# A change to a kernel

A Trainium2 kernel in raw Bass. Each change is traced through the code before it is run; then its result is given, and at the end why.

## The inputs

From the reference program:

~~~python
D_MODEL = 2048
BATCH = 1
SEQ = 256
DEPTH = 1
RET_HEADS = 8
RET_DK = 128
RET_DV = 256
RET_CHUNK = 128
ROPE_BASE = 10000.0
SWA_Q_HEADS = 16
SWA_KV_HEADS = 4
SWA_HEAD_DIM = 64
SWA_WINDOW = 128
SWA_BLOCK = 128
D_FF = 5632
CONV_WIDTH = 3
RMS_EPS = 1e-6
RET_QK_W = RET_HEADS * RET_DK
RET_V_W = RET_HEADS * RET_DV
SWA_Q_W = SWA_Q_HEADS * SWA_HEAD_DIM
SWA_KV_W = SWA_KV_HEADS * SWA_HEAD_DIM
IN_WIDTHS = (RET_QK_W, RET_QK_W, RET_V_W, RET_V_W, SWA_Q_W, SWA_KV_W, SWA_KV_W, D_MODEL, D_MODEL)
IN_WIDTH = sum(IN_WIDTHS)
IN_SPLITS = tuple(int(s) for s in np.cumsum(IN_WIDTHS)[:-1])
kernel_name = "hybrid_retention_swa_sink_convffn"
_drawn_inputs = setup_inputs
def setup_inputs(seed: int = 0) -> dict:
    key = jax.random.key(seed)
    ks = jax.random.split(key, 16)
    f = jnp.float32
    L = DEPTH
    def nrm(k, shape, scale):
        return jax.random.normal(k, shape, f) * scale
    return {
        "x": jax.random.normal(ks[0], (BATCH, SEQ, D_MODEL), f),
        "g_pre_mix": 1.0 + nrm(ks[1], (L, D_MODEL), 0.02),
        "w_in": nrm(ks[2], (L, D_MODEL, IN_WIDTH), D_MODEL ** -0.5),
        "w_ret_o": nrm(ks[3], (L, RET_V_W, D_MODEL), RET_V_W ** -0.5),
        "w_swa_o": nrm(ks[4], (L, SWA_Q_W, D_MODEL), SWA_Q_W ** -0.5),
        "w_out": nrm(ks[5], (L, D_MODEL, D_MODEL), D_MODEL ** -0.5),
        "swa_sinks": nrm(ks[6], (L, SWA_Q_HEADS), 0.5),
        "g_post_mix": 1.0 + nrm(ks[7], (L, D_MODEL), 0.02),
        "g_pre_ffn": 1.0 + nrm(ks[8], (L, D_MODEL), 0.02),
        "w_up": nrm(ks[9], (L, D_MODEL, 2 * D_FF), D_MODEL ** -0.5),
        "conv_w": nrm(ks[10], (L, CONV_WIDTH, 2 * D_FF), CONV_WIDTH ** -0.5),
        "conv_b": nrm(ks[11], (L, 2 * D_FF), 0.01),
        "w_down": nrm(ks[12], (L, D_FF, D_MODEL), D_FF ** -0.5),
        "g_post_ffn": 1.0 + nrm(ks[13], (L, D_MODEL), 0.02),
    }
def setup_inputs(seed=0):
    import zlib
    import numpy as np
    out = dict(_drawn_inputs(seed))
    spreads = {}
    factors = {'swa_sinks': 5.094,
     'g_post_mix': 3.433,
     'g_pre_ffn': 3.452,
     'conv_b': 6.883,
     'g_post_ffn': 4.806}
    for name, (base, spread) in spreads.items():
        noise = np.random.default_rng([zlib.crc32(name.encode()), seed]).standard_normal(out[name].shape)
        drawn = base * np.exp(spread * noise) if base else spread * noise
        out[name] = __import__('jax').numpy.asarray(drawn.astype(out[name].dtype))
    for name, factor in factors.items():
        out[name] = (out[name] * factor).astype(out[name].dtype)
    return out
~~~

## The kernel

This version passes the check below. Parts that the changes do not touch are left out, as marked.

~~~python
from contextlib import ExitStack
import numpy as np
import concourse.bass as bass
from concourse import mybir
ALU = mybir.AluOpType
ACT = mybir.ActivationFunctionType
AX = mybir.AxisListType
F32 = mybir.dt.float32
F32R = mybir.dt.float32r
I32 = mybir.dt.int32
P = 128
D_MODEL = 2048
SEQ = 256
TT = SEQ // P
KT = D_MODEL // P
RET_HEADS, RET_DK, RET_DV = 8, 128, 256
SWA_HEADS, SWA_KV, SWA_DH, WINDOW = 16, 4, 64, 128
D_FF = 5632
EPS = 1e-6
NB = 512
CHUNK = 2048
HALF = CHUNK // 2
RAW_SLOTS = 4
HALF_SLOTS = 4
SK_AT = 0
SV_AT = SK_AT + SWA_KV * SWA_DH
RQ_AT = SV_AT + SWA_KV * SWA_DH
RK_AT = RQ_AT + RET_HEADS * RET_DK
RV_AT = RK_AT + RET_HEADS * RET_DK
SQ_AT = RV_AT + RET_HEADS * RET_DV
RG_AT = SQ_AT + SWA_HEADS * SWA_DH
GR_AT = RG_AT + RET_HEADS * RET_DV
GS_AT = GR_AT + D_MODEL
PROJ_W = GS_AT + D_MODEL
PROJ_BLOCKS = PROJ_W // NB
G_MERGE = PROJ_BLOCKS
G_OUT = G_MERGE + 6
G_UP = G_OUT + 4
UP_GROUPS = D_FF // 256
G_DOWN = G_UP + UP_GROUPS
DOWN_GROUPS = D_FF // (4 * P)
GROUPS = G_DOWN + DOWN_GROUPS
H_MERGE, H_OUT, H_UP, H_DOWN = (8 * g for g in (G_MERGE, G_OUT, G_UP, G_DOWN))
FF_TILES = D_FF // P
FILL_H = 0
FILL_SWA = FILL_H + KT // 2
FILL_RET = FILL_SWA + 4
FILL_MIX = FILL_RET + KT // 2
FILL_H2 = FILL_MIX + KT // 2
VECTOR_PIECES = (((0, 1024), (1024, 1024)), ((0, 256), (256, 512), (1536, 512)))
POOL_PIECES = ((768, 256), (1024, 256), (1280, 256))
VECTOR_X2 = ((0, 0, 256), (1, 0, 256), (0, 256, 256), (1, 256, 256), (0, 512, 512), (1, 512, 512),
             (1, 1536, 512))
POOL_X2 = ((0, 2), (1, 2), (0, 3))
MASKED = -3.0e38
RSQRT_MAGIC = float(0x5F3759DF - (3 << 23) - (1 << 31))
def fill_bank(f):
    return 4 + f % 4
def build(nc, weights, x, x_t, g_pre, g_ffn, g_post_mix, g_post_ffn, sinks, conv, ident, decay, rope, band, out):
    with ExitStack() as ctx:
        base = (nc.sbuf_base + 31) // 32 * 32
        def place(name, shape, dt, at):
            return nc.alloc_sbuf_tensor_at(name, shape, dt, offset=base + at)
        def sem(name):
            return ctx.enter_context(nc.semaphore(name))
        RAW_AT = 0
        HI_AT = RAW_AT + RAW_SLOTS * CHUNK * 4
        LO_AT = HI_AT + HALF_SLOTS * HALF * 4
        XT_AT = LO_AT + HALF_SLOTS * HALF * 4
        NAT0_AT = XT_AT + KT * 2 * SEQ * 4
        NAT1_AT = NAT0_AT + PROJ_W * 4
        X_AT = NAT1_AT + PROJ_W * 4
        SMALL_AT = X_AT + TT * D_MODEL * 4
        raw = place("raw", [P, RAW_SLOTS, CHUNK], F32, RAW_AT)
        w_hi = place("w_hi", [P, HALF_SLOTS, HALF], F32R, HI_AT)
        w_lo = place("w_lo", [P, HALF_SLOTS, HALF], F32R, LO_AT)
        xt = place("xt", [P, KT, 2, SEQ], F32R, XT_AT)
        nat = place("nat", [P, TT, PROJ_W], F32, NAT0_AT)
        x_t_in = place("x_t_in", [P, KT, SEQ], F32, NAT0_AT + GR_AT * 4)
        x_in = place("x_in", [P, TT, D_MODEL], F32, X_AT)
        decay_sb = place("decay_sb", [P, RET_HEADS, 2 * P], F32, X_AT)
        rope_sb = place("rope_sb", [P, 2, 2, TT, 64], F32, X_AT + 8192)
        qk_rot = place("qk_rot", [P, 2, TT, P], F32, X_AT + 10240)
        swa_qk = place("swa_qk", [P, 2, TT, P], F32, X_AT + 12288)
        swa_qk_t = place("swa_qk_t", [P, 2, SEQ], F32, X_AT + 14336)
# ... lines 86 to 107 left out
        def tile(name, shape):
            at, size = small[0], 4 * int(np.prod(shape[1:]))
            small[0] += (size + 31) // 32 * 32
            return place(name, shape, F32, at)
# ... lines 112 to 130 left out
        swa_den = tile("swa_den", [P, 4])
        swa_rden = tile("swa_rden", [P, 4])
        out_ss = tile("out_ss", [P, TT, 4])
        tot_ss = tile("tot_ss", [P, TT])
        out_rms = tile("out_rms", [P, TT])
        x2_ss = tile("x2_ss", [P, TT])
        x2_rms = tile("x2_rms", [P, TT])
        down_ss = tile("down_ss", [P, TT, 4])
        rs_v = tile("rs_v", [P, RET_HEADS * TT])
        rs_y = tile("rs_y", [P, TT])
        rs_t = tile("rs_t", [P, RET_HEADS * TT])
        diag = place("diag", [P, TT, P], F32, NAT0_AT + RG_AT * 4 - 2048)
        ps = ctx.enter_context(nc.psum_tensor("ps", [P, 8, NB], F32))
        x_t_landed = [sem(f"x_t_landed{i}") for i in range(8)]
        x_landed = [sem(f"x_landed{i}") for i in range(4)]
        quarter_landed = [sem(f"quarter_landed{i}") for i in range(4)]
        quarter_hi = sem("quarter_hi")
        quarter_lo = sem("quarter_lo")
        first_landed = [sem(f"first_landed{i}") for i in range(8)]
        small_landed = [sem(f"small_landed{i}") for i in range(5)]
        tables_landed = [sem(f"tables_landed{i}") for i in range(3)]
        x_again_landed = sem("x_again_landed")
        gain_mix_landed = sem("gain_mix_landed")
        gain_ffn_landed = sem("gain_ffn_landed")
        raw_landed = [sem(f"raw_landed{i}") for i in range(RAW_SLOTS)]
        hi_ready = sem("hi_ready")
        lo_ready = sem("lo_ready")
        weights_used = sem("weights_used")
        fill_done = sem("fill_done")
        fill_hi = sem("fill_hi")
        fill_lo = sem("fill_lo")
        order = sem("order")
        ones_ready = sem("ones_ready")
        x_squared = sem("x_squared")
        x_rms_ready = sem("x_rms_ready")
        z_free = sem("z_free")
        pool_order = sem("pool_order")
        qk_rotated = sem("qk_rotated")
        swa_staged = sem("swa_staged")
        ret_t_done = sem("ret_t_done")
        ret_t_copied = sem("ret_t_copied")
        ret_s_done = sem("ret_s_done")
        ret_masked = sem("ret_masked")
        ret_av_done = sem("ret_av_done")
        ret_out = sem("ret_out")
        swa_t_done = sem("swa_t_done")
        swa_t_copied = sem("swa_t_copied")
        swa_s_done = sem("swa_s_done")
        swa_max = sem("swa_max")
        swa_exp = sem("swa_exp")
        swa_pt_done = sem("swa_pt_done")
        swa_pt_copied = sem("swa_pt_copied")
        swa_av_done = sem("swa_av_done")
        swa_out = sem("swa_out")
        gate_tanh = sem("gate_tanh")
        ret_gated = sem("ret_gated")
        swa_gate_tanh = sem("swa_gate_tanh")
        swa_merged = sem("swa_merged")
        mixed_ready = sem("mixed_ready")
        out_tile0 = sem("out_tile0")
        last_used = sem("last_used")
        out_squared = sem("out_squared")
        x2_ready = sem("x2_ready")
        x2_scaled = sem("x2_scaled")
        x2_pool_ready = sem("x2_pool_ready")
        x2_squared = sem("x2_squared")
        diag_ready = sem("diag_ready")
# ... lines 198 to 218 left out
        def pair(f):
            if f < FILL_SWA:
                return x_t_in[:, 2 * f:2 * f + 2, :]
            return ps[:, fill_bank(f), :].rearrange("p (q t) -> p q t", q=2)
        def fill_tile(f):
            return 2 * f if f < FILL_SWA else 2 * (f - FILL_H2)
        def mix_view(kt, n, part):
            at = (kt % 8) * 2 * SEQ
            v = mix_t[:, kt // 8, at:at + n * 2 * SEQ].rearrange("p (q l t) -> p q l t", q=n, l=2)
            return v[:, :, part, :]
        def fill_target(f, part):
            if FILL_MIX <= f < FILL_H2:
                return mix_view((f - FILL_MIX) * 2, 2, part)
            target, start = ((xt, FILL_H) if f < FILL_SWA else (swa_xt, FILL_SWA) if f < FILL_RET
                             else (xt, FILL_RET) if f < FILL_MIX else (xt, FILL_H2))
            b = (f - start) * 2
            return target[:, b:b + 2, part, :]
        def half_slot(k, part):
            return (w_hi, w_lo)[part][:, k % HALF_SLOTS, :]
        def last_slot(k, part):
            if k < HALF_SLOTS:
                return half_slot(k, part)
            at = 4 * (k - HALF_SLOTS) + 2 * part
            return xt[:, at:at + 2].rearrange("p q l t -> p (q l t)")
        block = ctx.enter_context(nc.Block())
        @block.sync
        def _(sp):
            wv = weights.rearrange("(g j) p n -> g j p n", j=RAW_SLOTS)
            for k in range(8):
# ... lines 248 to 250 left out
                if k < 2:
                    for q in range(2 * k, 2 * k + 2):
                        cols = slice(q * NB, (q + 1) * NB)
                        sp.dma_start(raw[:, 0, cols], wv[0, 0][:, cols]).then_inc(quarter_landed[q], 16)
                else:
                    sp.dma_start(raw[:, k // 2, part], wv[0, k // 2][:, part]).then_inc(first_landed[k], 16)
            xv = x.rearrange("(t p) n -> p t n", p=P)
# ... lines 258 to 275 left out
        def _(pool):
# ... lines 277 to 286 left out
            def rotate(s):
                lo = qk[:, :, :, bass.ds(RET_DK * s, 64)]
                hi = qk[:, :, :, bass.ds(RET_DK * s + 64, 64)]
                for n, (half, table) in enumerate(((lo, 0), (hi, 1), (lo, 1), (hi, 0))):
                    last = pool.tensor_tensor(rot_tmp[:, n], half, rope_sb[:, table], ALU.mult)
                last.then_inc(pool_order, 1)
                pool.wait_ge(pool_order, s + 1)
                pool.tensor_tensor(qk_rot[:, :, :, 0:64], rot_tmp[:, 0], rot_tmp[:, 1], ALU.subtract)
                pool.tensor_tensor(qk_rot[:, :, :, 64:128], rot_tmp[:, 2], rot_tmp[:, 3], ALU.add)\
                    .then_inc(qk_rotated, 1)
            def stage(s, kv, with_k):
                last = pool.tensor_copy(swa_qk[:, 0], nat[:, :, bass.ds(SQ_AT + P * s, P)])
                for a in range(2 * with_k):
                    last = pool.tensor_copy(swa_qk[:, 1, :, 64 * a:64 * a + 64],
                                            nat[:, :, bass.ds(SK_AT + SWA_DH * kv, SWA_DH)])
                last.then_inc(swa_staged, 1)
            def heads(i, first):
                for u in range(2):
                    s = 2 * i + u
                    if not (first and u == 0):
                        pool.wait_ge(ret_t_done, s)
                        pool.wait_ge(qk_rotated, s)
                    rotate(s)
                    if first:
                        pool.wait_ge(z_free, 11 + u)
                    if not (first and u == 0):
                        pool.wait_ge(swa_t_done, s)
                    stage(s, i, u == 0)
# ... lines 315 to 322 left out
            pool.wait_ge(x_again_landed, 16)
            for n, (t, c) in enumerate(POOL_X2):
                cols = slice(c * NB, (c + 1) * NB)
                pool.wait_ge(x2_scaled, n + 1)
                pool.tensor_tensor(x2[:, t, cols], nat[:, t, GS_AT:PROJ_W][:, cols],
                                   nat[:, t, RG_AT:GR_AT][:, cols], ALU.add).then_inc(x2_pool_ready, 1)
            pool.wait_ge(fill_done, FILL_H2 + 8 - FILL_SWA)
            pool.dma_start(gain_ffn[:], g_post_ffn).then_inc(gain_ffn_landed, 16)
            pool.wait_ge(rms_copied, 1)
            def scale_group():
                pool.tensor_tensor(up_pad[:, :, 2:SEQ + 2], up_lo[:], x2_rms_b[:], ALU.mult)\
                    .then_inc(up_scaled, 1)
# ... lines 335 to 339 left out
                scale_group()
            for n, (c, n_cols) in enumerate(POOL_PIECES):
                cols = slice(c, c + n_cols)
                pool.wait_ge(piece_scaled, n + 1)
                pool.tensor_tensor(y_out[:, 1, cols], y_out[:, 1, cols], x2[:, 1, cols], ALU.add)\
                    .then_inc(pool_result, 1)
        @block.scalar
        def _(act):
            def split_hi(g, k, slot=half_slot):
                if isinstance(g, int) and g == 0:
                    act.wait_ge(first_landed[k], 16)
                elif k % 2 == 0:
                    act.wait_ge(raw_landed[k // 2], 16 * g)
                if not (isinstance(g, int) and (8 * g + k < HALF_SLOTS or slot is last_slot and k >= HALF_SLOTS)):
                    act.wait_ge(weights_used, 8 * g + k - (HALF_SLOTS - 1))
                nc.scalar.activation(slot(k, 0),
                                     raw[:, k // 2, (k % 2) * HALF:(k % 2 + 1) * HALF],
                                     ACT.Copy).then_inc(hi_ready, 1)
            def high(f, scale=1.0, gain=None):
                if f < FILL_SWA:
                    act.wait_ge(x_t_landed[f], 16)
                else:
                    act.wait_ge(fill_done, f - FILL_SWA + 1)
                if gain is None:
                    nc.scalar.activation(fill_target(f, 0), pair(f), ACT.Copy, scale=scale)\
                        .then_inc(fill_hi, 1)
                    return
                kt = fill_tile(f)
                for q in range(2):
                    last = nc.scalar.activation(fill_target(f, 0)[:, q, :], pair(f)[:, q, :], ACT.Copy,
                                                scale=gain[:, kt + q:kt + q + 1])
                last.then_inc(fill_hi, 1)
            def evict(m, bank):
                act.wait_ge(weights_used, 8 * m + 8)
                for t in range(TT):
                    last = nc.scalar.activation(nat[:, t, bass.ds(NB * m, NB)], ps[:, bank + t, :],
                                                ACT.Copy, scale=x_rms[:, t:t + 1])
                last.then_inc(z_free, 1)
            act.dma_start(g_pre_sb[:], g_pre).then_inc(small_landed[0], 16)
            act.wait_ge(ones_ready, 1)
            nc.scalar.activation(swa_m[:], ones[:, 0:4], ACT.Copy).then_inc(z_free, 1)
            act.wait_ge(small_landed[0], 16)
            for k in range(2):
                high(FILL_H + k, gain=g_pre_sb)
                for q in range(2):
                    act.wait_ge(quarter_landed[2 * k + q], 16)
                    nc.scalar.activation(w_hi[:, k, q * NB:(q + 1) * NB],
                                         raw[:, 0, (2 * k + q) * NB:(2 * k + q + 1) * NB], ACT.Copy)\
                        .then_inc(hi_ready if q else quarter_hi, 1)
            for k in range(2, 8):
                high(FILL_H + k, gain=g_pre_sb)
                split_hi(0, k)
            for k in range(8):
                split_hi(1, k)
                if k % 2 == 1:
                    cols = slice(k // 2 * NB, (k // 2 + 1) * NB)
                    act.wait_ge(x_landed[k // 2], 16)
                    nc.scalar.activation(nat[:, 1, GS_AT:PROJ_W][:, cols], x_in[:, 1, cols], ACT.Square,
                                         accum_out=x_ss[:, 1, k // 2:k // 2 + 1]).then_inc(x_squared, 1)
            split_hi(2, 0)
            act.wait_ge(x_rms_ready, 1)
            evict(0, 0)
            for k in range(1, 8):
# ... lines 403 to 460 left out
            for n in range(4):
                for k in range(12):
                    split_hi(G_MERGE + (12 * n + k) // 8, (12 * n + k) % 8)
                    if n == 0:
# ... lines 465 to 467 left out
                        if 3 <= k <= 6:
                            high(FILL_RET + 2 * (k - 3))
                            high(FILL_RET + 2 * (k - 3) + 1)
                    elif k in (5, 6):
                        high(FILL_MIX + 2 * (n - 1) + k - 5, scale=0.5)
                    if k == 6:
# ... lines 474 to 476 left out
            def take_root(count, t=0, n=TT):
                act.wait_ge(tot_ready, count)
                nc.scalar.activation(root[:, t:t + n], tot_ss[:, t:t + n], ACT.Sqrt, bias=eps_sb[:], scale=1.0 / D_MODEL)\
                    .then_inc(root_ready, 1)
            def squares(t, nb, bank):
                nc.scalar.activation(nat[:, t, GR_AT + NB * nb:GR_AT + NB * (nb + 1)], ps[:, bank + t, :],
                                     ACT.Square, accum_out=out_ss[:, t, nb:nb + 1]).then_inc(out_squared, 1)
            for p_ in range(2):
                for k in range(16):
                    split_hi(G_OUT + 2 * p_ + k // 8, k % 8)
                    if p_ == 0 and k in (5, 6):
                        high(FILL_MIX + 6 + k - 5, scale=0.5)
                    if p_ == 1 and k == 1:
                        nc.scalar.activation(load_table[:], eps_sb[:], ACT.Sqrt)
                    if p_ == 1 and k == 3:
                        act.wait_ge(weights_used, H_OUT + 16)
                        for nb, bank in ((0, 2), (1, 4)):
                            for t in range(TT):
                                squares(t, nb, bank)
            for k in range(2):
                split_hi(G_UP, k)
            act.wait_ge(weights_used, H_UP - 2)
            for t in range(TT):
                squares(t, 2, 0)
            split_hi(G_UP, 2)
            act.wait_ge(out_tile0, 1)
            squares(0, 3, 2)
            act.wait_ge(weights_used, H_UP)
            squares(1, 3, 2)
            take_root(1)
            split_hi(G_UP, 3)
            act.wait_ge(out_rms_ready, 1)
            for t, c in POOL_X2:
                part = nat[:, t, GS_AT + NB * c:GS_AT + NB * (c + 1)]
                nc.scalar.activation(part, part, ACT.Copy, scale=out_rms[:, t:t + 1]).then_inc(x2_scaled, 1)
            act.wait_ge(small_landed[2], 16)
            for k in range(8):
                high(FILL_H2 + k, gain=g_ffn_sb)
                if k in (5, 7):
                    split_hi(G_UP, 4 + k // 7)
            act.wait_ge(x2_ready, len(VECTOR_X2))
            act.wait_ge(x2_pool_ready, len(POOL_X2))
            for t in range(TT):
                nc.scalar.activation(nat[:, t, GS_AT:PROJ_W], x2[:, t, :], ACT.Square,
                                     accum_out=x2_ss[:, t:t + 1]).then_inc(x2_squared, 1)
            for k in (6, 7):
                split_hi(G_UP, k)
            def up_tile(i, f):
                return 2 * i + f if f < 2 else FF_TILES + 2 * i + f - 2
            def up_group_out(i, k, bank):
                if k == 3:
                    act.wait_ge(weights_used, H_UP + 8 * i + 8)
                    nc.scalar.activation(up_lo[:], ps[:, bank:bank + 4, SEQ:2 * SEQ], ACT.Copy)\
                        .then_inc(up_low, 1)
                if k == 6:
                    act.wait_ge(up_scaled, i + 1)
                    for f in range(4):
                        c = conv_sb[:, bass.ds(up_tile(i, f), 1), :]
                        last = nc.scalar.activation(conv_o[:, f, :], up_pad[:, f, 0:SEQ], ACT.Identity,
                                                    scale=c[:, 0, 0:1], bias=c[:, 0, 3:4])
                    last.then_inc(tap0, 1)
                if k == 7:
                    act.wait_ge(taps, i + 1)
                    nc.scalar.activation(gelu_o[:], conv_o[:, 2:4, :], ACT.Gelu_apprx_tanh)\
                        .then_inc(gelu, 1)
            act.wait_ge(small_landed[4], 16)
            for k in range(8):
                split_hi(G_UP + 1, k)
                if k == 5:
                    act.wait_ge(rms_spread, 1)
# ... lines 547 to 556 left out
            def stage_hi(i, par):
                nc.scalar.activation(y_split[:, par, :, 0, :], y_t[:, bass.ds(4 * i, 4), :], ACT.Copy)\
                    .then_inc(y_hi, 1)
# ... lines 560 to 580 left out
                split_hi(G_DOWN + 10, k, last_slot)
            for t in range(TT):
                for nb in range(4):
                    act.wait_ge(last_used, 8 * t + 2 * nb + 2)
                    nc.scalar.activation(raw[:, nb, t * NB:(t + 1) * NB], ps[:, 2 * nb + t, :], ACT.Square,
                                         accum_out=down_ss[:, t, nb:nb + 1]).then_inc(down_squared, 1)
                take_root(2 + t, t, 1)
            act.wait_ge(out_rms_ready, 3)
            for c, n_cols in POOL_PIECES:
                cols = slice(c, c + n_cols)
                nc.scalar.activation(y_out[:, 1, cols], y_out[:, 1, cols], ACT.Copy,
                                     scale=out_rms[:, 1:2]).then_inc(piece_scaled, 1)
            for n, (c, n_cols) in enumerate(POOL_PIECES):
                cols = slice(c, c + n_cols)
                act.wait_ge(pool_result, n + 1)
                act.dma_start(out.rearrange("(t p) n -> p t n", p=P)[:, 1, cols], y_out[:, 1, cols])\
                    .then_inc(pool_stored, 16)
        @block.vector
        def _(dve):
            chain = [0]
            def link(ins):
                ins.then_inc(order, 1)
                chain[0] = chain[0] + 1
                dve.wait_ge(order, chain[0])
            def split_lo(g, k, slot=half_slot):
                dve.wait_ge(hi_ready, 8 * g + k + 1)
                nc.vector.tensor_tensor(slot(k, 1),
                                        raw[:, k // 2, (k % 2) * HALF:(k % 2 + 1) * HALF],
                                        slot(k, 0).bitcast(F32), ALU.subtract)\
                    .then_inc(lo_ready, 1)
            def low(f, scale=1.0, gain=None):
                dve.wait_ge(fill_hi, f + 1)
                hi = fill_target(f, 0).bitcast(F32)
                if gain is None:
                    nc.vector.scalar_tensor_tensor(out=fill_target(f, 1), in0=pair(f), scalar=scale, in1=hi,
                                                   op0=ALU.mult, op1=ALU.subtract).then_inc(fill_lo, 1)
                    return
                kt = fill_tile(f)
                for q in range(2):
                    last = nc.vector.scalar_tensor_tensor(
                        out=fill_target(f, 1)[:, q, :], in0=pair(f)[:, q, :],
                        scalar=gain[:, kt + q:kt + q + 1], in1=hi[:, q, :],
                        op0=ALU.mult, op1=ALU.subtract)
                last.then_inc(fill_lo, 1)
            def rsqrt(y, ss, n, width, signal=None):
                v, t = rs_v[:, 0:n], rs_t[:, 0:n]
                link(nc.vector.tensor_scalar(v, ss, 1.0 / width, EPS, ALU.mult, ALU.add))
                link(nc.vector.tensor_scalar(y.bitcast(I32), v.bitcast(I32), -0.5, RSQRT_MAGIC,
                                             ALU.mult, ALU.add))
                for n_, scale in enumerate((64.0, 16.0, 4.0)):
                    link(nc.vector.scalar_tensor_tensor(out=t, in0=y, scalar=scale, in1=y,
                                                        op0=ALU.mult, op1=ALU.mult))
                    link(nc.vector.tensor_tensor(t, t, v, ALU.mult))
                    last = nc.vector.scalar_tensor_tensor(out=y, in0=t, scalar=-3.0, in1=y,
                                                          op0=ALU.add, op1=ALU.mult)
                    if n_ < 2 or signal is None:
                        link(last)
                    else:
                        last.then_inc(signal[0], 1)
                        dve.wait_ge(*signal)
            def rms_from_root(ss, count, at=0, n=TT):
                tiles = slice(at, at + n)
                v, t, y, tot = rs_v[:, tiles], rs_t[:, tiles], rs_y[:, tiles], tot_ss[:, tiles]
                nc.vector.tensor_reduce(tot, ss[:, tiles], AX.X, ALU.add).then_inc(tot_ready, 1)
                dve.wait_ge(tot_ready, count)
                nc.vector.tensor_scalar(v, tot, 1.0 / D_MODEL, EPS, ALU.mult, ALU.add)
                dve.wait_ge(root_ready, count)
                link(nc.vector.reciprocal(y, root[:, tiles]))
                link(nc.vector.scalar_tensor_tensor(out=t, in0=y, scalar=-0.5, in1=y,
                                                    op0=ALU.mult, op1=ALU.mult))
                link(nc.vector.tensor_tensor(t, t, v, ALU.mult))
                nc.vector.scalar_tensor_tensor(out=out_rms[:, tiles], in0=t, scalar=1.5, in1=y,
                                               op0=ALU.add, op1=ALU.mult).then_inc(out_rms_ready, 1)
                dve.wait_ge(out_rms_ready, count)
            nc.vector.memset(ones[:], 1.0).then_inc(ones_ready, 1)
            nc.vector.memset(eps_sb[:], EPS)
            dve.wait_ge(small_landed[0], 16)
            for k in range(2):
                low(FILL_H + k, gain=g_pre_sb)
                for q in range(2):
                    cols = slice(q * NB, (q + 1) * NB)
                    dve.wait_ge(hi_ready if q else quarter_hi, k + 1)
                    nc.vector.tensor_tensor(w_lo[:, k, cols],
                                            raw[:, 0, (2 * k + q) * NB:(2 * k + q + 1) * NB],
                                            w_hi[:, k, cols].bitcast(F32), ALU.subtract)\
                        .then_inc(lo_ready if q else quarter_lo, 1)
            for k in range(2, 8):
                low(FILL_H + k, gain=g_pre_sb)
# ... lines 669 to 688 left out
            LINKS = 5
# ... lines 690 to 755 left out
            def gates(n):
                return (nat[:, :, GR_AT + NB * n:GR_AT + NB * (n + 1)],
                        nat[:, :, GS_AT + NB * n:GS_AT + NB * (n + 1)])
            def merge_swa(n):
                dve.wait_ge(weights_used, H_MERGE + 12 * n + 4)
                dve.wait_ge(swa_gate_tanh, n + 1)
                gs = gates(n)[1]
                nc.vector.scalar_tensor_tensor(out=gs, in0=gs, scalar=1.0, in1=ps[:, 2:4, :],
                                               op0=ALU.add, op1=ALU.mult).then_inc(swa_merged, 1)
            def merge_ret(n):
                dve.wait_ge(weights_used, H_MERGE + 12 * n + 12)
                gr, gs = gates(n)
                link(nc.vector.scalar_tensor_tensor(out=gr, in0=gr, scalar=1.0, in1=ps[:, 0:2, :],
                                                    op0=ALU.add, op1=ALU.mult))
                nc.vector.tensor_tensor(gr, gr, gs, ALU.add).then_inc(mixed_ready, 1)
            for n in range(4):
                for k in range(12):
                    split_lo(G_MERGE + (12 * n + k) // 8, (12 * n + k) % 8)
                    if n == 0:
                        if 3 <= k <= 6:
                            low(FILL_RET + 2 * (k - 3))
                            low(FILL_RET + 2 * (k - 3) + 1)
                    else:
                        if k == 3:
                            merge_ret(n - 1)
# ... lines 781 to 784 left out
            def scale_out(t, nb, bank):
                dve.wait_ge(out_squared, 2 * nb + t + 1)
                return nc.vector.tensor_tensor(nat[:, t, GS_AT + NB * nb:GS_AT + NB * (nb + 1)],
                                               ps[:, bank + t, :], gain_mix[:, NB * nb:NB * (nb + 1)],
                                               ALU.mult)
            for p_ in range(2):
                for k in range(16):
                    split_lo(G_OUT + 2 * p_ + k // 8, k % 8)
                    if p_ == 0:
                        if k == 3:
                            merge_ret(3)
                        if k in (5, 6):
                            low(FILL_MIX + 6 + k - 5, scale=0.5)
                    elif k == 3:
                        dve.wait_ge(gain_mix_landed, 16)
                        for nb, bank in ((0, 2), (1, 4)):
                            for t in range(TT):
                                scale_out(t, nb, bank).then_inc(out_scaled, 1)
            for k in range(2):
                split_lo(G_UP, k)
            for t in range(TT):
                scale_out(t, 2, 0)
            split_lo(G_UP, 2)
            link(scale_out(0, 3, 2))
            dve.wait_ge(out_squared, 4 * TT)
            rms_from_root(out_ss, 1)
            dve.wait_ge(x_again_landed, 16)
            def residual(t, c, n_cols):
                cols = slice(c, c + n_cols)
                nc.vector.scalar_tensor_tensor(out=x2[:, t, cols], in0=nat[:, t, GS_AT:PROJ_W][:, cols],
                                               scalar=out_rms[:, t:t + 1],
                                               in1=nat[:, t, RG_AT:GR_AT][:, cols],
                                               op0=ALU.mult, op1=ALU.add).then_inc(x2_ready, 1)
            for piece in VECTOR_X2[:-1]:
                residual(*piece)
            for c in range(4):
                low(FILL_H2 + 2 * c, gain=g_ffn_sb)
                low(FILL_H2 + 2 * c + 1, gain=g_ffn_sb)
                if c == 1:
                    link(scale_out(1, 3, 2))
                    residual(*VECTOR_X2[-1])
                if c > 0:
                    split_lo(G_UP, 2 + c)
            nc.vector.memset(up_pad[:, :, 0:2], 0.0).then_inc(up_free, 1)
            dve.wait_ge(x2_squared, 2)
            rsqrt(x2_rms[:], x2_ss[:], TT, D_MODEL)
            for t in range(TT):
                last = nc.vector.tensor_scalar(diag[:, t, :], ident_sb[:], x2_rms[:, t:t + 1], None, ALU.mult)
            last.then_inc(diag_ready, 1)
            for k in (6, 7):
                split_lo(G_UP, k)
            def up_tile(i, f):
                return 2 * i + f if f < 2 else FF_TILES + 2 * i + f - 2
            UP_LINKS = 1
            def up_group_out(i, k, bank):
                if k == 3:
                    dve.wait_ge(up_low, i + 1)
                    nc.vector.tensor_tensor(up_lo[:], ps[:, bank:bank + 4, 0:SEQ], up_lo[:],
                                            ALU.add).then_inc(up_free, 1)
                if k == 6:
                    dve.wait_ge(tap0, i + 1)
                    for tap in (1, 2):
                        for f in range(4):
                            last = nc.vector.scalar_tensor_tensor(
                                out=conv_o[:, f, :], in0=up_pad[:, f, tap:tap + SEQ],
# ... lines 850 to 869 left out
            def stage_lo(i, par):
                dve.wait_ge(y_hi, i + 1)
                nc.vector.tensor_tensor(y_split[:, par, :, 1, :], y_t[:, bass.ds(4 * i, 4), :],
                                        y_split[:, par, :, 0, :].bitcast(F32), ALU.subtract)\
                    .then_inc(y_lo, 1)
# ... lines 875 to 891 left out
            def scale_down(t, nb):
                dve.wait_ge(down_squared, 4 * t + nb + 1)
                return nc.vector.tensor_tensor(y_out[:, t, nb * NB:(nb + 1) * NB], ps[:, 2 * nb + t, :],
                                               gain_ffn[:, nb * NB:(nb + 1) * NB], ALU.mult)
# ... lines 896 to 910 left out
        def _(pe):
            mm = nc.tensor.matmul
            def products(h, k, left, bank, first, last, wait=None, early=None):
# ... lines 914 to 917 left out
                for t in range(TT):
                    o = ps[:, bank + t, :]
                    for q in range(2):
                        cols = slice(q * NB, (q + 1) * NB)
                        mm(o, left(q, 0, t), hi[:, cols], start=first and q == 0, stop=False,
                           skip_group_check=True)
                        mm(o, left(q, 0, t), lo[:, cols], start=False, stop=False, skip_group_check=True)
                        ins = mm(o, left(q, 1, t), hi[:, cols], start=False, stop=last and q == 1,
                                 skip_group_check=True)
                    if early is not None and t == 0:
                        ins.then_inc(early, 1)
                ins.then_inc(weights_used, 1)
            def from_xt(kt0):
                return lambda q, part, t: xt[:, kt0 + q, part, t * P:(t + 1) * P]
            def fill(f, source):
                pe.wait_ge(fill_lo, f - 3)
                for q in range(2):
                    for t in range(TT):
                        o = ps[:, fill_bank(f), q * SEQ + t * P:q * SEQ + (t + 1) * P]
                        ins = nc.tensor.transpose(o, source(q, t), ident_sb[:])
                ins.then_inc(fill_done, 1)
            def keep_warm(n):
                for _ in range(n):
                    mm(ps[:, 7, 0:P], ones[:], ones[:], start=True, stop=True)
            def early_half(k):
                left = from_xt(2 * k)
                pe.wait_ge(fill_hi, k + 1)
                for part, w, ready in ((0, w_hi, (quarter_hi, hi_ready)), (1, w_hi, None),
                                       (0, w_lo, (quarter_lo, lo_ready))):
                    if ready is None:
                        pe.wait_ge(fill_lo, k + 1)
                    for q in range(2):
                        if ready is not None:
                            pe.wait_ge(ready[q], k + 1)
                        for t in range(TT):
                            ins = mm(ps[:, t, :], left(q, part, t), w[:, k, q * NB:(q + 1) * NB],
                                     start=k == 0 and ready is not None and w is w_hi and q == 0, stop=False,
                                     skip_group_check=True)
                ins.then_inc(weights_used, 1)
# ... lines 957 to 960 left out
            for k in range(2, 8):
                products(k, k, from_xt(2 * k), 0, False, k == 7, wait=(fill_lo, k + 1))
            def projection(m, k, bank):
                wait = (z_free, m) if k == 0 else None
                products(8 * m + k, k, from_xt(2 * k), bank, k == 0, k == 7, wait=wait)
            with pe.Fori(0, 5) as i:
# ... lines 967 to 996 left out
            def retention_out(s):
                pe.wait_ge(ret_masked, s + 1)
                v = [nat[:, t, bass.ds(RV_AT + RET_DV * s, RET_DV)] for t in range(TT)]
                mm(ps[:, 4, 0:RET_DV], ret_s[:, 0:P], v[0], start=True, stop=True)
                mm(ps[:, 4, RET_DV:], ret_s[:, P:2 * P], v[0], start=True, stop=False)
                mm(ps[:, 4, RET_DV:], ret_s[:, 2 * P:3 * P], v[1], start=False, stop=True)\
                    .then_inc(ret_av_done, 1)
            def window_transposes(s):
                pe.wait_ge(swa_exp, s + 1)
                for a in range(2):
                    for j in range(3):
                        cols = slice(j * P, (j + 1) * P)
                        ins = nc.tensor.transpose(ps[:, 7 - 2 * a, cols], swa_p[:, a, cols], ident_sb[:])
                ins.then_inc(swa_pt_done, 1)
            def window_out(s, kv):
                pe.wait_ge(swa_pt_copied, s + 1)
                v = [nat[:, t, bass.ds(SV_AT + SWA_DH * kv, SWA_DH)] for t in range(TT)]
                for a in range(2):
                    o = [ps[:, 6, SWA_DH * (2 * a + t):SWA_DH * (2 * a + t + 1)] for t in range(TT)]
                    mm(o[0], swa_pt[:, a, 0:P], v[0], start=True, stop=True)
                    mm(o[1], swa_pt[:, a, P:2 * P], v[0], start=True, stop=False)
                    ins = mm(o[1], swa_pt[:, a, 2 * P:3 * P], v[1], start=False, stop=True)
                ins.then_inc(swa_av_done, 1)
# ... lines 1020 to 1034 left out
            def fill_heads(f):
                at = RV_AT + (f - FILL_RET) * 2 * P if f >= FILL_RET else SQ_AT + (f - FILL_SWA) * 2 * P
                fill(f, lambda q, t: nat[:, t, at + q * P:at + (q + 1) * P])
            pe.wait_ge(swa_out, SWA_HEADS // 2)
# ... lines 1039 to 1043 left out
            def fill_mix(f):
                at = GR_AT + (f - FILL_MIX) * 2 * P
                pe.wait_ge(mixed_ready, (f - FILL_MIX) // 2 + 1)
                fill(f, lambda q, t: nat[:, t, at + q * P:at + (q + 1) * P])
            pe.wait_ge(ret_gated, 4)
            for n in range(4):
                for k in range(12):
                    if n == 0 and k < 4:
                        fill_heads(FILL_RET + 2 * k)
                        fill_heads(FILL_RET + 2 * k + 1)
                    if n > 0 and k in (2, 3):
                        fill_mix(FILL_MIX + 2 * (n - 1) + k - 2)
                    if k == 0:
                        pe.wait_ge(*((z_free, PROJ_BLOCKS) if n == 0 else (swa_merged, n)))
                    if k == 4:
                        pe.wait_ge(*((z_free, PROJ_BLOCKS + 1) if n == 0 else (mixed_ready, n)))
                    h = H_MERGE + 12 * n + k
                    if k < 4:
                        products(h, k, lambda q, part, t: swa_xt[:, 2 * k + q, part, t * P:(t + 1) * P],
                                 2, k == 0, k == 3, wait=(fill_lo, FILL_SWA + k + 1) if n == 0 else None)
                    else:
                        products(h, k, from_xt(2 * (k - 4)), 0, k == 4, k == 11,
                                 wait=(fill_lo, FILL_RET + k - 4 + 1) if n == 0 else None)
            for p_, banks in enumerate(((2, 4), (0, 2))):
                for k in range(16):
                    group, b, e = k // 4, k // 2 % 2, k % 2
                    kt0 = 4 * group + 2 * e
                    if p_ == 0 and k in (2, 3):
                        fill_mix(FILL_MIX + 6 + k - 2)
                    if k == 0:
                        pe.wait_ge(*((swa_merged, 4) if p_ == 0 else (mixed_ready, 4)))
                    if k == 2:
                        pe.wait_ge(*((fill_lo, FILL_MIX + 6) if p_ == 0 else (out_scaled, TT)))
                    products(H_OUT + 16 * p_ + k, k,
                             lambda q, part, t: mix_view(kt0 + q, 1, part)[:, 0, t * P:(t + 1) * P],
                             banks[b], group == 0 and e == 0, group == 3 and e == 1,
                             wait=(fill_lo, FILL_MIX + kt0 // 2 + 1) if p_ == 0 else None,
                             early=out_tile0 if p_ == 1 and k == 15 else None)
            def up_half(i, k, bank):
                if k == 0 and not (isinstance(i, int) and i == 0):
                    pe.wait_ge(up_free, i)
                pe.wait_ge(lo_ready, 8 * i + (H_UP + k + 1))
                hi, lo = w_hi[:, k % HALF_SLOTS, :], w_lo[:, k % HALF_SLOTS, :]
                kt0 = k % 4 * 4
                for q in range(4):
                    kt = kt0 + q
                    if isinstance(i, int) and i == 0 and k < 4 and q % 2 == 0:
                        pe.wait_ge(fill_lo, FILL_H2 + kt // 2 + 1)
                    for f in range(2):
                        o = ps[:, bank + 2 * (k // 4) + f, :]
                        cols = slice(q * 2 * P + f * P, q * 2 * P + (f + 1) * P)
                        mm(o, hi[:, cols], xt[:, kt, :, :].rearrange("p l t -> p (l t)"),
                           start=kt == 0, stop=False, skip_group_check=True)
                        ins = mm(o[:, 0:SEQ], lo[:, cols], xt[:, kt, 0, :],
                                 start=False, stop=kt == KT - 1, skip_group_check=True)
                ins.then_inc(weights_used, 1)
            def fill_h2(b):
                pe.wait_ge(x2_ready, (2, 4, 6, 6, 6, 6, 7, 7)[b])
                if b >= 4:
                    pe.wait_ge(x2_pool_ready, (2, 3)[b // 2 - 2])
                fill(FILL_H2 + b, lambda q, t: x2[:, t, (2 * b + q) * P:(2 * b + q + 1) * P])
            keep_warm(13)
            for b in range(4):
                fill_h2(b)
            for k in range(8):
                if k in (1, 2):
                    fill_h2(2 * k + 2)
                    fill_h2(2 * k + 3)
                up_half(0, k, 0)
            for k in range(8):
                if k == 2:
                    pe.wait_ge(diag_ready, 1)
                    for n in range(2):
                        for t in range(TT):
                            at = n * SEQ + t * P
                            ins = mm(ps[:, 6, at:at + P], ones[:], diag[:, t, :], start=True, stop=True)
                    ins.then_inc(rms_spread, 1)
                if k == 4:
                    pe.wait_ge(rms_copied, 1)
                up_half(1, k, 4)
            with pe.Fori(0, 10) as ii:
                for u in range(2):
                    for k in range(8):
                        up_half(2 * ii + 2 + u, k, 4 * u)
            def down(i, par, first):
                for k in range(8):
                    if k == 0:
                        pe.wait_ge(y_lo, i + 1)
                    if first and k in (0, 4):
                        pe.wait_ge(up_free, UP_GROUPS + k // 4)
                    e = k % 2
                    products(8 * i + (H_DOWN + k), k,
                             lambda q, part, t: y_split[:, par, 2 * e + q, part, t * P:(t + 1) * P],
                             2 * (k // 2), first and e == 0, False)
            def down_last(par):
                pe.wait_ge(y_lo, DOWN_GROUPS)
                for t in range(TT):
                    for k in range(8):
# ... lines 1142 to 1145 left out
                        for q in range(2):
# ... lines 1147 to 1150 left out
                            mm(o, yh, lo[:, cols], start=False, stop=False, skip_group_check=True)
                            ins = mm(o, yl, hi[:, cols], start=False, stop=k % 2 == 1 and q == 1,
                                     skip_group_check=True)
                        ins.then_inc(last_used, 1)
# ... lines 1155 to 1173 left out
    before = np.where(k > q, 0.0, MASKED)
# ... lines 1175 to 1177 left out
    def blocks(w):
        k, n = w.shape
        return w.reshape(k // (4 * P), 4, P, n // NB, NB).transpose(3, 0, 2, 1, 4)
# ... lines 1181 to 1190 left out
def kernel(x, g_pre_mix, w_in, w_ret_o, w_swa_o, w_out, swa_sinks, g_post_mix,
# ... lines 1192 to 1211 left out
    args = {k: nc.dram_tensor(k, v.shape, mybir.dt.from_np(v.dtype), kind="ExternalInput").ap()
            for k, v in arrays.items()}
    out = nc.dram_tensor("out", (SEQ, D_MODEL), F32, kind="ExternalOutput").ap()
# ... lines 1215 to 1218 left out
~~~

## The check

Each version is built for the chip and then run in the instruction-level simulator with its race detector on. The run must end, and the outputs must be finite and agree with the reference within bounds. A version can fail by a data race, a semaphore race, a deadlock, NaN or inf, wrong values, a read of memory that it has not written, or a refusal by the build. The simulator fills memory that was never written with NaN and refuses most reads of bytes that still belong to an earlier tile.

## Change 1, to the kernel above

~~~diff
--- before.py
+++ after.py
@@ -49,9 +49,8 @@
 FILL_H2 = FILL_MIX + KT // 2
 VECTOR_PIECES = (((0, 1024), (1024, 1024)), ((0, 256), (256, 512), (1536, 512)))
 POOL_PIECES = ((768, 256), (1024, 256), (1280, 256))
-VECTOR_X2 = ((0, 0, 256), (1, 0, 256), (0, 256, 256), (1, 256, 256), (0, 512, 512), (1, 512, 512),
-             (1, 1536, 512))
-POOL_X2 = ((0, 2), (1, 2), (0, 3))
+VECTOR_X2 = ((0, 0, 256), (1, 0, 256), (0, 256, 256), (1, 256, 256), (0, 512, 512), (1, 1536, 512))
+POOL_X2 = ((1, 1), (0, 2), (1, 2), (0, 3))
 MASKED = -3.0e38
 RSQRT_MAGIC = float(0x5F3759DF - (3 << 23) - (1 << 31))
 def fill_bank(f):
@@ -159,6 +158,7 @@
         fill_done = sem("fill_done")
         fill_hi = sem("fill_hi")
         fill_lo = sem("fill_lo")
+        h2_tile0_lo = sem("h2_tile0_lo")
         order = sem("order")
         ones_ready = sem("ones_ready")
         x_squared = sem("x_squared")
@@ -506,12 +506,16 @@
             take_root(1)
             split_hi(G_UP, 3)
             act.wait_ge(out_rms_ready, 1)
-            for t, c in POOL_X2:
+            def scale_for_pool(t, c):
                 part = nat[:, t, GS_AT + NB * c:GS_AT + NB * (c + 1)]
                 nc.scalar.activation(part, part, ACT.Copy, scale=out_rms[:, t:t + 1]).then_inc(x2_scaled, 1)
+            for t, c in POOL_X2[:2]:
+                scale_for_pool(t, c)
             act.wait_ge(small_landed[2], 16)
             for k in range(8):
                 high(FILL_H2 + k, gain=g_ffn_sb)
+                if k in (1, 3):
+                    scale_for_pool(*POOL_X2[2 + k // 2])
                 if k in (5, 7):
                     split_hi(G_UP, 4 + k // 7)
             act.wait_ge(x2_ready, len(VECTOR_X2))
@@ -621,6 +625,8 @@
                         out=fill_target(f, 1)[:, q, :], in0=pair(f)[:, q, :],
                         scalar=gain[:, kt + q:kt + q + 1], in1=hi[:, q, :],
                         op0=ALU.mult, op1=ALU.subtract)
+                    if f == FILL_H2 and q == 0:
+                        last.then_inc(h2_tile0_lo, 1)
                 last.then_inc(fill_lo, 1)
             def rsqrt(y, ss, n, width, signal=None):
                 v, t = rs_v[:, 0:n], rs_t[:, 0:n]
@@ -815,7 +821,7 @@
                                                scalar=out_rms[:, t:t + 1],
                                                in1=nat[:, t, RG_AT:GR_AT][:, cols],
                                                op0=ALU.mult, op1=ALU.add).then_inc(x2_ready, 1)
-            for piece in VECTOR_X2[:-1]:
+            for piece in VECTOR_X2[:5]:
                 residual(*piece)
             for c in range(4):
                 low(FILL_H2 + 2 * c, gain=g_ffn_sb)
@@ -1087,8 +1093,11 @@
                 kt0 = k % 4 * 4
                 for q in range(4):
                     kt = kt0 + q
-                    if isinstance(i, int) and i == 0 and k < 4 and q % 2 == 0:
-                        pe.wait_ge(fill_lo, FILL_H2 + kt // 2 + 1)
+                    if isinstance(i, int) and i == 0:
+                        if kt == 0 and k == 0:
+                            pe.wait_ge(h2_tile0_lo, 1)
+                        elif k < 4 and (kt == 1 or kt % 2 == 0):
+                            pe.wait_ge(fill_lo, FILL_H2 + kt // 2 + 1)
                     for f in range(2):
                         o = ps[:, bank + 2 * (k // 4) + f, :]
                         cols = slice(q * 2 * P + f * P, q * 2 * P + (f + 1) * P)
@@ -1098,9 +1107,9 @@
                                  start=False, stop=kt == KT - 1, skip_group_check=True)
                 ins.then_inc(weights_used, 1)
             def fill_h2(b):
-                pe.wait_ge(x2_ready, (2, 4, 6, 6, 6, 6, 7, 7)[b])
-                if b >= 4:
-                    pe.wait_ge(x2_pool_ready, (2, 3)[b // 2 - 2])
+                pe.wait_ge(x2_ready, (2, 4, 5, 5, 5, 5, 6, 6)[b])
+                if b >= 2:
+                    pe.wait_ge(x2_pool_ready, (1, 3, 4)[b // 2 - 1])
                 fill(FILL_H2 + b, lambda q, t: x2[:, t, (2 * b + q) * P:(2 * b + q + 1) * P])
             keep_warm(13)
             for b in range(4):
~~~

### Trace

1. The hunks, in order.
- Constants: the piece (1, 512, 512) leaves `VECTOR_X2`, now 6 entries. `POOL_X2` becomes ((1,1),(0,2),(1,2),(0,3)), 4 entries.
- New semaphore `h2_tile0_lo`.
- ScalarE: `scale_for_pool` scales in place `nat[:, t, GS_AT+512c : +512]`. Two calls come before the `high` loop, and one each after `high` at k=1 and k=3. It touches `x2_scaled` and `out_rms`.
- VectorE `low`: an increment of `h2_tile0_lo` on the q=0 instruction of f = FILL_H2.
- VectorE: `VECTOR_X2[:5]` in place of `[:-1]`.
- TensorE `up_half(0, ...)`: kt=0 at k=0 waits on `h2_tile0_lo`; kt=1 and even kt wait on `fill_lo`.
- TensorE `fill_h2`: new counts for `x2_ready` and `x2_pool_ready`.

2. Constants. FILL_H=0, FILL_SWA=8, FILL_RET=12, FILL_MIX=20, FILL_H2=28. `fill_bank(28+b)` = 4 + b%4. `fill` waits `fill_lo >= f-3`, increments `fill_done`; `high(f)` waits `fill_done >= f-7`.

3. Is every column of `x2` written once? Tile 0: vector 0–256, 256–512, 512–1024; pool c=2 (1024–1536), c=3 (1536–2048). Tile 1: vector 0–256, 256–512, 1536–2048; pool c=1 (512–1024), c=2 (1024–1536). Both tiles are covered with no overlap. `VECTOR_X2[:5]` of six entries equals `[:-1]`, and `residual(*VECTOR_X2[-1])` is still (1,1536,512), giving `x2_ready` = 6.

4. ScalarE indices. k=1: `2 + 1//2` = 2, piece (1,2). k=3: `2 + 3//2` = 3, piece (0,3). `x2_scaled` counts 1..4 in the order of `POOL_X2`, and the pool loop waits `x2_scaled >= n+1` for entry n. The pool writes `x2_pool_ready` 1..4 in the same order: (1,1), (0,2), (1,2), (0,3).

5. Who writes the new piece (1,1) before ScalarE reads it? `scale_out(1, 1, 4)` in the p_=1, k=3 block on VectorE writes `nat[:, 1, GS_AT+512:+512]`. VectorE later passes `link(scale_out(0, 3, 2))`, then increments `out_rms_ready` in `rms_from_root`; ScalarE waits `act.wait_ge(out_rms_ready, 1)` before all four calls. The Trainium skill, page "PSUM — Partial Sum Buffer", states that VectorE's queue is strict FIFO and that an increment attached to an engine instruction fires on completion. TensorE's wait on `out_scaled` is not needed for this edge. The old vector residual that read this piece unscaled is gone, so the scale is applied exactly once. Operands are SBUF for ScalarE and for the pool, legal for both.

6. Do the `fill_h2` counts cover the columns? b reads columns 256b..256b+256 of both tiles.
- b=0: `x2_ready` 2, pieces (0,0) and (1,0). b=1: 4, the two 256-pieces.
- b=2,3 (512–1024): `x2_ready` 5 gives tile 0; index `b//2-1` = 0 gives pool 1, piece (1,1).
- b=4,5 (1024–1536): pool 3, pieces (0,2) and (1,2).
- b=6,7 (1536–2048): `x2_ready` 6 gives tile 1; pool 4 gives (0,3).
Each read has its writer behind a wait.

7. Can the later scaling close a cycle? TensorE order: fill 0,1,2,3; up_half k=0; fill 4,5; k=1; fill 6,7; k=2...
- Fills 0–3 need pool 1, which needs `x2_scaled` 1, issued before the `high` loop, and `x_again_landed`.
- Fill 4 needs pool 3, so scale (1,2), after `high(29)`, which needs `fill_done` 22, fill b=1. Already issued.
- Fill 6 needs pool 4, after `high(31)`, which needs fill b=3. Also earlier. It needs `x2_ready` 6, issued by VectorE after `low(31)`.
- up_half(0,0) needs `lo_ready` H_UP+1 and `fill_lo` 29, 30; `low(28)`, `low(29)` need only `high(28)`, `high(29)`.
- up_half(0,3) needs `split_lo(G_UP,3)` at c=1; k=4 needs `split_hi(G_UP,4)` after `high(33)`, waiting `weights_used` H_UP+1, met by k=0.
- The pool's following wait, `fill_done >= 28`, is met by fill b=7.
No wait points forward to an instruction that depends on it.

8. The new semaphore. In `low(28, gain=...)` q=0 carries `h2_tile0_lo`, q=1 carries `fill_lo`; each instruction has one increment. `low` is called with f=28 once, at c=0. One increment, one wait for 1: no ambiguity. The wait sits under `isinstance(i, int) and i == 0`, so the `Fori` trips never see it.

9. Is `xt[:, 0, :, :]` complete at `h2_tile0_lo` = 1? The matmul reads part 0 and part 1 of kt=0. Part 1 is the output of the q=0 instruction itself. Part 0 comes from `high(28)`, and `low` begins with `dve.wait_ge(fill_hi, f + 1)`, 29, incremented by the last activation of `high(28)`. Both halves are ordered. For kt=1: `fill_lo >= 28+0+1` = 29, the q=1 instruction. kt=2: 30; kt=3 rides on it. k=1: kt=4 waits 31, kt=6 waits 32. k=3: kt=12 waits 35, kt=14 waits 36. For k=4, kt=0 again: the first branch fails as k≠0, the second as k≥4, and the k=0..3 waits have already passed.

10. Does the earlier start collide in PSUM? The kt=0 matmuls write banks 0 and 1 (`bank + 2*(k//4) + f`, bank 0). VectorE's q=1 instruction, still running, reads bank 4 and writes `xt[:, 1, 1, :]`, which the kt=0 matmuls do not read. Earlier readers of banks 0 and 1 are `squares(t, 2, 0)` and `scale_out(t, 2, 0)`, which precede `out_rms_ready` and hence `x2_ready`, waited on in fill b=0. Banks 2 and 3 are first written at k=4: `link(scale_out(1, 3, 2))` reads bank 3 before `x2_ready` 6, waited on by fill b=6. Those banks are clear.

11. Bank reuse of fills. Fill b=4 (f=32, bank 4) waits `fill_lo >= 29`, after both reads of `low(28)`, which follow `high(28)`. Unchanged, and still sufficient.

12. Neighbours of the moved ScalarE instructions. `scale_for_pool(1,2)` sits between `high(29)` and `high(30)`, which touch PSUM, `xt` and `g_ffn_sb`, not `nat`. The later `Square` into `nat[:, t, GS_AT:PROJ_W]` overwrites the scaled pieces; it follows `x2_ready >= 6` and `x2_pool_ready >= 4` through `len(...)`, and each pool add followed its scale through `x2_scaled`. The vector pieces and the scaled pieces are disjoint by step 3; `scale_out(1,3,2)` writes tile 1, block 3, while ScalarE scales tile 0, block 3.

13. The placement of `x2` and the pool's lines before `x_again_landed` are left out; the change adds no new dependence on them in the printed lines.

14. Weighing. Columns are covered once, counts match, no cycle appears and the new semaphore has one writer. The riskiest new access is the kt=0 matmul reading `xt[:, 0]` early, closed by `pe.wait_ge(h2_tile0_lo, 1)` together with `dve.wait_ge(fill_hi, f + 1)`; next is the transpose of tile 1, columns 512–1024, closed by the `x2_pool_ready` wait at b=2. The version should pass.

Verdict before the run: it passes the check (chance of passing: 90 in 100).

### Result

The version passed the check.

## Why change 1 passed

A near version failed with a data race:

~~~text
PsumBankConflict: PSUM bank conflict (core 0): DVE READ(ps) and the earlier Activation READ(ps) both use PSUM bank 4, partitions 0-31, and nothing orders them: the earlier instruction is Activation instruction #480 and engine DVE is only synchronized with Activation instructions through #479.
Prior Instruction I-1179 : ACT Activation out=[dt.float32r@xt_52_set+512:[[8192, 128], [1, 256]]] in=[dt.float32@ps_set+2304:[[4096, 128], [1, 256]], 0, dt.float32@g_ffn_sb_87_set+1:[[16, 128], [1, 1]], 0] func=ActivationFunctionType.Copy  update:S[fill_hi]++1
[cut]
~~~

From that version to this one:

~~~diff
--- before.py
+++ after.py
@@ -159,5 +159,4 @@
         fill_hi = sem("fill_hi")
         fill_lo = sem("fill_lo")
-        h2_tile0_hi = sem("h2_tile0_hi")
         h2_tile0_lo = sem("h2_tile0_lo")
         order = sem("order")
@@ -370,6 +369,4 @@
                     last = nc.scalar.activation(fill_target(f, 0)[:, q, :], pair(f)[:, q, :], ACT.Copy,
                                                 scale=gain[:, kt + q:kt + q + 1])
-                    if f == FILL_H2 and q == 0:
-                        last.then_inc(h2_tile0_hi, 1)
                 last.then_inc(fill_hi, 1)
             def evict(m, bank):
@@ -617,6 +614,5 @@
                     .then_inc(lo_ready, 1)
             def low(f, scale=1.0, gain=None):
-                if f != FILL_H2:
-                    dve.wait_ge(fill_hi, f + 1)
+                dve.wait_ge(fill_hi, f + 1)
                 hi = fill_target(f, 0).bitcast(F32)
                 if gain is None:
@@ -626,6 +622,4 @@
                 kt = fill_tile(f)
                 for q in range(2):
-                    if f == FILL_H2:
-                        dve.wait_ge(*((h2_tile0_hi, 1) if q == 0 else (fill_hi, f + 1)))
                     last = nc.vector.scalar_tensor_tensor(
                         out=fill_target(f, 1)[:, q, :], in0=pair(f)[:, q, :],
~~~

The place most open to breaking is the early start on f = FILL_H2 (28), whose fill sits in PSUM bank `fill_bank(28)` = 4 + 28 % 4 = 4. `high(28)` reads that bank on ScalarE with two activations, q=0 and q=1, and `low(28)` reads it on VectorE. The change signals TensorE after the q=0 instruction of `low`, but keeps `dve.wait_ge(fill_hi, f + 1)` at the head of `low`. `fill_hi` is carried by the q=1 activation, so both ScalarE reads of bank 4 are finished before VectorE touches it.

The near version skipped that wait for f = FILL_H2 and let q=0 of `low` go on `h2_tile0_hi`. The message names the other party: I-1179, the activation with `update:S[fill_hi]++1` and `g_ffn_sb_87_set+1`, that is q=1, one instruction past the point DVE was synchronized with (#480 against #479). The DVE instruction is cut from the message; by the diff it is q=0 of `low(28)`, which waits for `h2_tile0_hi` alone, while q=1 waits for `fill_hi` and so for #480. The two read different columns, 0–256 and 256–512, of one bank.

The rule comes from the Trainium skill, page "PSUM — Partial Sum Buffer": two engines on one bank and quadrant at once collide, reads against reads and disjoint columns included. The message agrees. The chip was not run.

The trace in hindsight. Step 9 decided it: it quoted `dve.wait_ge(fill_hi, f + 1)`, 29, carried by the last activation of `high(28)`. It used that line for part 0 of `xt`; the line's other task, keeping ScalarE's and VectorE's reads of bank 4 apart, was only touched in step 11 ("which follow `high(28)`") and never put as a question in step 10. Steps 6 and 7 closed the counts and the cycle question. Step 13 rested on left-out lines, the placement of `x2` and the pool's earlier code; the simulator run settles that doubt for the check only.

To carry over. When a wait is split finer so that a consumer starts after half of a PSUM tile, check that every other engine's access to that bank, reads of other columns included, is still ordered before it. A finer signal for SBUF data that TensorE reads, as `h2_tile0_lo` is for `xt`, needs only the writers of that data ordered before the read; the PSUM banks that the earlier consumer itself writes still have to be clear, as step 10 checked for banks 0 and 1.
